# A change to a kernel

A Trainium2 kernel in raw Bass. Each change is traced through the code before it is run; then its result is given, and at the end why.

## The inputs

From the reference program:

~~~python
D_MODEL = 1024
BATCH = 1
SEQ = 512
DEPTH = 2
CHUNK = 64
Q_BLOCK = 128
N_A_LAYERS = DEPTH // 2
N_B_LAYERS = DEPTH - N_A_LAYERS
CONV_WIDTH = 31
D_FF = 4 * D_MODEL
N_HEADS = 8
QK_NOPE_DIM = 128
QK_ROPE_DIM = 64
QK_HEAD_DIM = QK_NOPE_DIM + QK_ROPE_DIM
V_HEAD_DIM = 128
Q_LORA_RANK = 384
KV_LORA_RANK = 256
ROPE_BASE = 10000.0
RMS_EPS = 1e-6
LN_EPS = 1e-5
DEPTH_2 = 1
DN_HEADS = 4
DN_HEAD_DIM = 128
DN_WIDTH = DN_HEADS * DN_HEAD_DIM
DN_QKV_WIDTH = 3 * DN_WIDTH
DN_CONV = 4
DN_CHUNK = 64
SWA_HEADS = 8
SWA_KV_HEADS = 2
SWA_HEAD_DIM = 64
SWA_GROUP = SWA_HEADS // SWA_KV_HEADS
SWA_WIDTH = SWA_HEADS * SWA_HEAD_DIM
SWA_KV_WIDTH = SWA_KV_HEADS * SWA_HEAD_DIM
WINDOW = 128
SWA_BLOCK = 128
REL_BUCKETS = 32
REL_MAX_DIST = 128
N_BRANCHES = 2
D_FF_2 = ((8 * D_MODEL // 3 + 255) // 256) * 256
D_IN = DN_QKV_WIDTH + DN_WIDTH + 2 * DN_HEADS + SWA_WIDTH + 2 * SWA_KV_WIDTH + N_BRANCHES * D_MODEL
EPS = 1e-6
_drawn_inputs = setup_inputs
def setup_inputs(seed=0):
    out = dict(first_inputs(seed))
    for name, value in second_inputs(seed + 1).items():
        if name != "x":
            out[name + "_2"] = value
    return out
def setup_inputs(seed=0):
    import zlib
    import numpy as np
    out = dict(_drawn_inputs(seed))
    spreads = {}
    factors = {'conv_b_pw1': 2.763,
     'conv_ln_b': 2.687,
     'mla_q_norm_g': 3.72,
     'attn_norm_2': 8.0,
     'dn_out_norm_2': 8.0,
     'swa_q_norm_2': 8.0,
     'swa_k_norm_2': 8.0,
     'swa_sinks_2': 200.0,
     'rel_bias_2': 23.291,
     'ffn_norm_2': 7.877}
    for name, (base, spread) in spreads.items():
        noise = np.random.default_rng([zlib.crc32(name.encode()), seed]).standard_normal(out[name].shape)
        drawn = base * np.exp(spread * noise) if base else spread * noise
        out[name] = __import__('jax').numpy.asarray(drawn.astype(out[name].dtype))
    for name, factor in factors.items():
        out[name] = (out[name] * factor).astype(out[name].dtype)
    return out
~~~

## The kernel

This version passes the check below. Parts that the changes do not touch are left out, as marked.

~~~python
import math
from contextlib import ExitStack
import concourse.bass as bass
from concourse import mybir
from concourse.alu_op_type import AluOpType as ALU
F32 = mybir.dt.float32
F32R = mybir.dt.float32r
ACT = mybir.ActivationFunctionType
AX_X = mybir.AxisListType.X
P = 128
SEQ = 512
TT = SEQ // P
D = 1024
DT = D // P
D_FF = 4096
FF_BLOCKS = D_FF // D
TAPS = 31
PAD = TAPS - 1
PE_TAPS, POOL_TAPS, POOL_LAST = 4, 8, 7
DVE_TAPS = TAPS - PE_TAPS - POOL_TAPS
LAST_TAPS = 5
EVENS, ODDS = (DVE_TAPS + 1) // 2, DVE_TAPS // 2
# ... lines 23 to 91 left out
def runs(first, last, breaks=()):
# ... lines 93 to 100 left out
def build(nc, A, out):
    ctx = ExitStack()
    with ctx:
        def sb(name, shape, dt=F32):
            return ctx.enter_context(nc.sbuf_tensor(name, shape, dt))
        def sem(name):
            return ctx.enter_context(nc.semaphore(name))
# ... lines 108 to 116 left out
        Z = sb("Z", [P, 16, SEQ])
        E = sb("E", [P, 6, SEQ])
        SQ = sb("SQ", [P, 2, SEQ])
        NT = sb("NT", [P, 2, SEQ])
        RS = sb("RS", [P, SEQ])
# ... lines 122 to 124 left out
        ps = ctx.enter_context(nc.psum_tensor("ps", [P, 8, SEQ], F32))
        SUMS, ROOT, SHIFT, REST_MEAN, SILU = 4, 5, 0, 3, (6, 7)
        SCORE, TURN, OUTPUT = (4, 5, 0, 1), (6, 2), (7, 3)
# ... lines 128 to 139 left out
        UW = SEQ + PAD
        U = Z[:, 0:9, :].rearrange("p a b -> p (a b)")[:, 0:DT * UW].rearrange("p (t n) -> p t n", n=UW)
        diag = [[Z[:, 9 + j, k * P:(k + 1) * P] for k in range(PE_TAPS)] for j in range(2)]
        last_diag = [Z[:, 11 + i // 4, i % 4 * P:(i % 4 + 1) * P] for i in range(LAST_TAPS)]
        pool_sum, TAP_BANK, ODD_BANK = (E[:, 0, :], E[:, 1, :]), (6, 7), (4, 5)
        product = [E[:, 2 + i % 4, :] for i in range(POOL_TAPS)]
# ... lines 146 to 154 left out
        UNIT_SCORE, UNIT_TURN, UNIT_OUT = (5, 4), 6, 7
        dn_square = (E[:, 5, :], RS[:, :])
# ... lines 157 to 178 left out
        state_wq = tuple(t.rearrange("p a n -> p (a n)") for t in (NT[:, 0:2, :], Y[:, 0:2, :]))
        state_w = tuple(by_quarter(t)[:, :, ::3, :] for t in (NT[:, 0:2, :], Y[:, 0:2, :]))
# ... lines 181 to 195 left out
        HALF = SEQ // 2
        TOK = (slice(0, HALF), slice(HALF, SEQ))
        sq_half = SQ[:, :, :].rearrange("p a (h n) -> p (a h) n", n=HALF)
        presum, PRE_SUMS = NT[:, 0, :], (6, 4, 6, 6, 6)
# ... lines 200 to 211 left out
        def bcast_heads(m):
            return m.unsqueeze(1).to_broadcast([P, DN_H, P])
        raw_loaded = [sem("raw_loaded_even"), sem("raw_loaded_odd")]
        hi_ready, lo_ready, chunk_done = sem("hi_ready"), sem("lo_ready"), sem("chunk_done")
        pair_free = [sem("pair_free_even"), sem("pair_free_odd")]
        ones_loaded, vecs_loaded, onehot_loaded = sem("ones_loaded"), sem("vecs_loaded"), sem("onehot_loaded")
        consts_loaded, x_loaded = sem("consts_loaded"), [sem(f"x_loaded_{i}") for i in range(DT // 2)]
        eps_ready, pads_zeroed, y_zeroed = sem("eps_ready"), sem("pads_zeroed"), sem("y_zeroed")
        dve_step, act_step = sem("dve_step"), sem("act_step")
        post_sq, post_added, evac_half, half_done, post_summed, post_root, scaled, resid_half = map(
            sem, ("post_sq", "post_added", "evac_half", "half_done", "post_summed", "post_root", "scaled",
                  "resid_half"))
        pre_hi, pre_lo, q_hi, q_lo, pre_sq, pre_added, pre_summed, pre_root = map(
            sem, ("pre_hi", "pre_lo", "q_hi", "q_lo", "pre_sq", "pre_added", "pre_summed", "pre_root"))
        squares_ready, squares_summed = sem("squares_ready"), sem("squares_summed")
        root_ready, root_read = sem("root_ready"), sem("root_read")
        split_hi, split_done = sem("split_hi"), sem("split_done")
        first_hi, first_lo, squares_added = sem("first_hi"), sem("first_lo"), sem("squares_added")
        out_hi, out_lo = sem("out_hi"), sem("out_lo")
        gate_ready, taps_done, conv_ready = sem("gate_ready"), sem("taps_done"), sem("conv_ready")
        diag_ready, pe_taps_done, products_scaled, products_added = map(
            sem, ("diag_ready", "pe_taps_done", "products_scaled", "products_added"))
        shift_summed, shift_ready, tile_shifted, products_shifted, rest_summed, rest_squared, var_ready, centred = map(
            sem, ("shift_summed", "shift_ready", "tile_shifted", "products_shifted", "rest_summed", "rest_squared", "var_ready",
                  "centred"))
        mean_ready, rest_centred = sem("mean_ready"), sem("rest_centred")
        hidden_sq, hidden_hi, hidden_ready = map(sem, ("hidden_sq", "hidden_hi", "hidden_ready"))
        out_stored = sem("out_stored")
        tables_loaded, rows_loaded = sem("tables_loaded"), sem("rows_loaded")
        rel_summed, rel_copied, rel_stored, bias_loaded, rel_ones = map(
            sem, ("rel_summed", "rel_copied", "rel_stored", "bias_loaded", "rel_ones"))
        rotated, roped = sem("rotated"), sem("roped")
        scores_ready, max_ready, probs_ready, probs_scaled, probs_turned, probs_back, pv_done = map(
            sem, ("scores_ready", "max_ready", "probs_ready", "probs_scaled", "probs_turned", "probs_back",
                  "pv_done"))
        slot_done, slot_free, z_free, dn_sq, dn_summed, dn_root, dn_normed = map(
            sem, ("slot_done", "slot_free", "z_free", "dn_sq", "dn_summed", "dn_root", "dn_normed"))
        ba_ready, softplus_in, softplus_out, decay_ready, decay_summed, decay_exps, beta_exp_ready = map(
            sem, ("ba_ready", "softplus_in", "softplus_out", "decay_ready", "decay_summed", "decay_exps",
                  "beta_exp_ready"))
        dn_taps_done, dn_silu_ready = sem("dn_taps_done"), sem("dn_silu_ready")
        spread_ready, rows_summed, products_ready, tokens_turned = map(
            sem, ("spread_ready", "rows_summed", "products_ready", "tokens_turned"))
        row_exp_ready, diffs_ready, decays_ready, a_ready, qk_ready, qe_ready, tok_ready = map(
            sem, ("row_exp_ready", "diffs_ready", "decays_ready", "a_ready", "qk_ready", "qe_ready", "tok_ready"))
        a_turned, at_ready, w_ready, w_copied, u_ready, u_copied = map(
            sem, ("a_turned", "at_ready", "w_ready", "w_copied", "u_ready", "u_copied"))
        level_p, level_m, level_q, level_x, level_turned, level_t, level_last, level_done = map(
            sem, ("level_p", "level_m", "level_q", "level_x", "level_turned", "level_t", "level_last", "level_done"))
        ws_ready, new_ready, sum_ready, o_ready, o_copied, state_ready, out_scaled, out_turned = map(
            sem, ("ws_ready", "new_ready", "sum_ready", "o_ready", "o_copied", "state_ready", "out_scaled", "out_turned"))
        merged_hi, gate_scaled, hidden_raw = map(sem, ("merged_hi", "gate_scaled", "hidden_raw"))
        z_ready = sem("z_ready")
        gated_ready, merged_ready, side_gate, side_clamped, side_gated, branch_stored, branch_loaded = map(
            sem, ("gated_ready", "merged_ready", "side_gate", "side_clamped", "side_gated", "branch_stored",
                  "branch_loaded"))
        block = ctx.enter_context(nc.Block())
        def tap(k, j, h=0):
            if isinstance(h, int):
                return vec("w_dw", k * DT + 2 * h + j)
            return PV[:, bass.ds(h * 2 + (VEC["w_dw"] + k * DT + j), 1)]
# ... lines 273 to 282 left out
        def weights_free(eng, c, h=0):
            if c >= DT + 2:
                eng.wait_ge(chunk_done, h * 2 + (c - 1))
            elif c >= 4:
# ... lines 287 to 295 left out
        def post_gain(i):
            name, at = (("mix_post", 0), ("ffn_post", 0), ("mix_post", DT), ("ffn_post", DT))[i]
            return lambda j: vec(name, at + j)
# ... lines 299 to 305 left out
        def rs_pair(tok=slice(0, SEQ)):
            return RS[:, tok].unsqueeze(1).to_broadcast([P, 2, tok.stop - tok.start])
# ... lines 308 to 322 left out
        def _(sp):
            def load(c, h=0):
# ... lines 325 to 328 left out
                dst = wraw[:, p, 0:w]
                if not isinstance(h, int):
                    src = src.rearrange("a p n -> p (a n)")
                sp.dma_start(dst, src).then_inc(raw_loaded[p], 16)
# ... lines 333 to 345 left out
            for c, n in runs(2, N_CHUNK, (START["pw2"] + 2, START["ffn_1"] + 4)
                              + tuple(range(START["ffn_0"] + 4, START["ffn_0"] + 5 + SW_H)) + tuple(range(START["side"] + 4, START["side"] + 13))):
                if START["side"] + 4 <= c < START["side"] + 12:
                    j = c - START["side"] - 4
                    emptied(sp, START["side"] + j)
                    sp.dma_start(branch_scratch.ap()[j], RS[:, :]).then_inc(branch_stored, 16)
# ... lines 352 to 361 left out
                if START["ffn_0"] + 4 <= c < START["ffn_0"] + 4 + SW_H:
                    sp.wait_ge(rel_copied, 1)
                    i = c - START["ffn_0"] - 4
                    sp.dma_start(rel_scratch.ap()[i:i + 1], rel_rows[i:i + 1, :].unsqueeze(1).to_broadcast(
# ... lines 366 to 381 left out
            for m in range(4):
                emptied(sp, N_CHUNK - 4 + m)
                sp.dma_start(out[:, 2 * m:2 * m + 2, :], resid[:, 2 * m:2 * m + 2, :]).then_inc(out_stored, 16)
            sp.wait_ge(out_stored, 64)
        @block.gpsimd
        def _(pool):
            def rest(c, h=0):
                p, w = c % 2, WIDTH[c]
                hi, lo = weights(c)
                pool.wait_ge(hi_ready, h * 2 + (c + 1))
                weights_free(pool, c, h)
                pool.tensor_tensor(lo[:, 0:w], wraw[:, p, 0:w], hi[:, 0:w], ALU.subtract).then_inc(lo_ready, 1)
            def add_products(j, n=POOL_TAPS):
                for i in range(1, n):
# ... lines 396 to 409 stand in the diff
            add_products(DT - 2)
            pool.wait_ge(shift_ready, 1)
            for j in range(3):
# ... lines 413 to 421 stand in the diff
            def out_rest():
                c = START["w_out"]
                p = c % 2
                pool.wait_ge(out_hi, 1)
                pool.wait_ge(chunk_done, c - 1)
                pool.tensor_tensor(wlo[:, p, 0:CW // 2], wraw[:, p, 0:CW // 2], whi[:, p, 0:CW // 2],
                                   ALU.subtract).then_inc(out_lo, 1)
                pool.wait_ge(hi_ready, c + 1)
                pool.tensor_tensor(wlo[:, p, CW // 2:CW], wraw[:, p, CW // 2:CW], whi[:, p, CW // 2:CW],
                                   ALU.subtract).then_inc(lo_ready, 1)
            for c, n in runs(DT + 2, N_CHUNK, [c + i for c in LAST for i in (0, 3)] +
                             [START["uq"] + 1, START["w_out"], START["w_out"] + 1, START["ffn_2"] + 3]):
                if c in BY_DVE:
                    continue
# ... lines 436 to 438 left out
                if n > 3:
                    with pool.Fori(0, n // 2) as h:
                        rest(c, h)
                        rest(c + 1, h)
                    if n % 2:
                        rest(c + n - 1)
                else:
                    for k in range(n):
                        rest(c + k)
        @block.scalar
        def _(act):
# ... lines 450 to 454 left out
            def head(c, h=0):
                if isinstance(h, int) and c + 2 * h >= N_CHUNK:
                    return
                p = c % 2
                w = WIDTH[c + 2 * h] if isinstance(h, int) else CW
                act.wait_ge(raw_loaded[p], h * 16 + 16 * (c // 2 + 1))
                weights_free(act, c, h)
                act.activation(weights(c)[0][:, 0:w], wraw[:, p, 0:w], ACT.Copy).then_inc(hi_ready, 1)
            def square(stage, src, j=0):
                at = SQUARES0[stage] + j
                if at >= 2:
                    act.wait_ge(squares_summed, at - 1)
                act.activation(SQ[:, at % 2, :], src, ACT.Square).then_inc(squares_ready, 1)
# ... lines 468 to 479 left out
            def split_heads(name, dst, n=8, j0=0):
                for j in range(j0, j0 + n):
                    act.wait_ge(root_read, READS0[name] + j + 1)
                    act.activation(dst(j), NT[:, (SPLIT0[name] + j) % 2, :], ACT.Copy).then_inc(split_hi, 1)
            def root_table():
                act.preload_act_table_set("natural_log_exp_and_others")
            def boundary(i):
# ... lines 487 to 499 left out
                def high(s, j, half):
                    (name, at, hi, _), hi_sem, _, _ = pre_norms(i)[s]
                    act.wait_ge(resid_half, DT * i + DT // 2 * half + j // 2 + 1)
                    act.activation(hi[:, j, TOK[half]], resid[:, j, TOK[half]], ACT.Copy,
                                   scale=vec(name, at + j)).then_inc(hi_sem, 1)
# ... lines 505 to 509 left out
                for m in range(2):
                    c = last - 3 + m
                    head(c + 2)
# ... lines 513 to 517 left out
                    if m == 0 and i == MIX0:
                        act.wait_ge(rel_summed, 1)
                        act.activation(rel_rows, ps[0:SW_H, 6, 0:RELW], ACT.Copy).then_inc(rel_copied, 1)
# ... lines 521 to 524 left out
                head(last + 1)
# ... lines 526 to 528 left out
                head(last + 2)
# ... lines 530 to 539 left out
                if i == FFN0:
                    for j in range(DT):
                        high(1, j, 1)
                    head(last + 3)
                pre_squares(1)
            def pre_root_of(i):
# ... lines 546 to 548 left out
                act.activation(RS[:, :], sums, ACT.Exp, scale=-0.5).then_inc(pre_root, 1)
# ... lines 550 to 557 left out
            def first_weights(c, half):
# ... lines 559 to 561 left out
                return act.activation(whi[:, c, w], wraw[:, c, w], ACT.Copy)
# ... lines 563 to 574 left out
            def tap_weights(j):
                if j >= 2:
                    act.wait_ge(pe_taps_done, j - 1)
                for k in range(PE_TAPS):
                    ins = act.activation(diag[j % 2][k], ident, ACT.Copy, scale=tap(k, j))
                ins.then_inc(diag_ready, 1)
            def sigmoid(j):
                multiplied(act, c0 + j)
                act.activation(SQ[:, j % 2, :], ps[:, 2 * (j % 2) + 1, :], ACT.Sigmoid,
                               bias=vec("b_pw1", DT + j)).then_inc(gate_ready, 1)
            def conv_products(j, n=POOL_TAPS):
                gated(act, j)
                for i in range(n):
                    if i >= 4:
                        act.wait_ge(products_added, j * (POOL_TAPS - 1) + max(1, i - 4))
                    elif i == 0 and j:
# ... lines 591 to 604 stand in the diff
                if j == DT - 1:
                    act.wait_ge(shift_summed, 1)
                    step(act.activation(ps[:, SHIFT, :], ps[:, SHIFT, :], ACT.Copy, scale=1.0 / P))
                    act.activation(RS[:, :], ps[:, SHIFT, :], ACT.Copy).then_inc(shift_ready, 1)
                sigmoid(j)
                conv_products(j, POOL_LAST if j == DT - 1 else POOL_TAPS)
            root_table()
            for j in range(DT):
                if j < DT - 1:
                    act.wait_ge(tile_shifted, j + 1)
                else:
                    act.wait_ge(conv_ready, DT)
                square("ln", Y[:, j, :], j)
            act.wait_ge(rest_summed, 1)
            act.activation(NT[:, 0, :], ps[:, REST_MEAN, :], ACT.Square, scale=1.0 / D).then_inc(rest_squared, 1)
            act.activation(RS[:, :], ps[:, REST_MEAN, :], ACT.Copy, scale=1.0 / D).then_inc(mean_ready, 1)
            act.wait_ge(var_ready, 1)
            step(act.activation(ps[:, ROOT, :], ps[:, SUMS, :], ACT.Ln, bias=eps_ln))
            act.activation(ps[:, ROOT, :], ps[:, ROOT, :], ACT.Exp, scale=-0.5).then_inc(root_ready, 1)
            base = SPLIT0["ln"]
            for j in range(DT):
                act.wait_ge(root_read, READS0["ln"] + j + 1)
                if j >= 2:
                    act.wait_ge(split_done, base + j - 1)
                step(act.activation(ps[:, SILU[j % 2], :], Y[:, j, :], ACT.Silu,
                                    scale=vec("ln_g", j), bias=vec("ln_b", j)))
                act.activation(hh[:, j, :], ps[:, SILU[j % 2], :], ACT.Copy).then_inc(split_hi, 1)
# ... lines 632 to 634 left out
            def ffn(layer):
                c0 = START[f"ffn_{layer}"]
                def block_of(b, n=8):
                    for j in range(n):
# ... lines 639 to 641 left out
                        if j < 4:
                            emptied(act, c, b * 4)
                            if first and j == 1:
                                head(c + 2)
# ... lines 646 to 650 left out
                        if not (first and j < 2):
                            head(c + 2, b * 4)
                head(c0 + 2)
# ... lines 654 to 660 left out
            def copy_pair(c, dst):
                multiplied(act, c)
                act.activation(dst, ps[:, pair(c):pair(c) + 2, :], ACT.Copy).then_inc(pair_free[c % 2], 1)
# ... lines 664 to 668 left out
            head(c0 + 3)
# ... lines 670 to 673 left out
            head(c0 + 4)
# ... lines 675 to 678 left out
            head(c + 2)
            square("q", E[:, 5, :], 2)
            copy_pair(c + 1, Z[:, 2:4, :])
            head(c + 3)
            root("q", Q_LORA, eps_rms)
            split_heads("q", lambda j: xh[:, 2 + j, :], 2)
            head(c + 4)
# ... lines 686 to 689 left out
            head(c + 5)
            for m in range(6):
                copy_pair(START["uq"] + m, (SQ[:, :, :], rope_raw)[m] if m < 2 else Y[:, 2 * m - 4:2 * m - 2, :])
                head(START["uq"] + m + 2)
            act.wait_ge(roped, 5)
            for m in range(4):
                c = START["uv"] + m
                multiplied(act, c)
                act.activation(V[:, :, m * 256:(m + 1) * 256],
                               ps[:, pair(c):pair(c) + 2, :].rearrange("p b (t n) -> p (b t) n", n=256),
                               ACT.Copy).then_inc(pair_free[c % 2], 1)
                if m < 2:
                    head(c + 2)
            def half_head(c, half):
# ... lines 704 to 707 left out
                ins = act.activation(whi[:, p, w], wraw[:, p, w], ACT.Copy)
                if half:
                    ins.then_inc(hi_ready, 1)
            def attend(n_keys, scale, group, dst):
                def back(it):
# ... lines 713 to 716 left out
                    act.activation(SQ[:, it % 2, 0:nk], ps[:, TURN[it % 2], 0:nk], ACT.Copy).then_inc(probs_back, 1)
                def output(g):
                    act.wait_ge(pv_done, group * (g + 1))
                    act.activation(dst(g), ps[:, OUTPUT[g % 2], :], ACT.Copy).then_inc(split_hi, 1)
# ... lines 721 to 737 left out
            head(START["sq"] + 1)
# ... lines 739 to 744 left out
            head(START["sv_ba"])
# ... lines 746 to 750 left out
            head(START["qkv"])
# ... lines 752 to 759 left out
            act.activation(sv_tok.rearrange("p (b t n) -> p b t n", t=2, n=P), sv_ba[:, :, :, 0:P],
                           ACT.Copy).then_inc(pair_free[c % 2], 1)
# ... lines 762 to 769 left out
            def decays():
                act.wait_ge(decay_summed, 1)
                act.activation(cols("cum"), ps[:, STAT, 0:16], ACT.Copy)
                act.activation(cols("rev_exp"), ps[:, STAT, 16:32], ACT.Exp)
                act.activation(cum_exp, ps[:, STAT, 0:16], ACT.Exp).then_inc(decay_exps, 1)
            def unit_exps(u):
# ... lines 776 to 779 left out
                for h in range(2):
                    at = ps[:, UNIT_SCORE[u % 2], h * 2 * P:h * 2 * P + unit_keys(u)]
                    ins = act.activation(at, at, ACT.Exp, bias=unit_col("neg_max", u, h),
                                         accum_out=unit_col("row_sum", u, h))
                ins.then_inc(probs_ready, 1)
            def unit_back(u):
# ... lines 786 to 788 left out
                act.activation(unit_halves(SQ[:, u % 2, :], u), unit_halves(ps[:, UNIT_TURN, :], u),
                               ACT.Copy).then_inc(probs_back, 1)
            def unit_output(j):
                act.wait_ge(pv_done, UNIT0 + 4 * (j + 1))
                act.activation(hh[:, 4 + j, :], ps[:, UNIT_OUT, :], ACT.Copy).then_inc(split_hi, 1)
            def z_copy(s):
# ... lines 795 to 799 left out
                act.activation(Z[:, s, :], ps[:, slot_bank(s), :], ACT.Copy).then_inc(
# ... lines 801 to 812 left out
            head(START["qkv"] + 1)
# ... lines 814 to 818 left out
            for s in range(1, SLOTS):
# ... lines 820 to 823 left out
                if s % 2 == 0:
                    head(slot_chunk(s) + 1)
# ... lines 826 to 844 left out
            def copy_out(n):
                r = other_rows(n)
                act.wait_ge(o_ready, n + 1)
                act.activation(out_tile(n // 2)[r], by_head(ps[r, WS, :]), ACT.Copy).then_inc(o_copied, 1)
            def norm_out(t):
# ... lines 850 to 857 left out
                for h in range(DN_H):
                    ins = act.activation(out_tile(t)[:, h, :], out_tile(t)[:, h, :], ACT.Copy,
                                         scale=col("ba", DN_H * t + h))
                ins.then_inc(out_scaled, 1)
            def side_sigmoid(j):
                act.wait_ge(side_clamped, j + 1)
                step(act.activation(RS[:, :], RS[:, :], ACT.Exp, scale=-1.0))
                step(act.activation(RS[:, :], RS[:, :], ACT.Ln, bias=1.0))
                act.activation(RS[:, :], RS[:, :], ACT.Exp, scale=-1.0).then_inc(side_gated, 1)
            def level_copy(t, lv):
                for g in range(2):
                    act.wait_ge(level_turned, 8 * t + 2 * lv + g - 1)
                    act.activation(inverse[g][:, HALF:SEQ], ps[:, LEVEL_Q[g], HALF:SEQ], ACT.Copy).then_inc(level_t, 1)
            for t in range(TT):
# ... lines 872 to 876 left out
                head(START["side"] + 2 * t + 1)
# ... lines 878 to 881 left out
                for h in range(DN_H):
                    k, hp = DN_H * t + h, slice(h * P, (h + 1) * P)
                    act.activation(kbe[:, hp], ps[:, K_TOK, hp], ACT.Copy, scale=col("beta_exp", k))
                    act.activation(k_rev(t)[:, h, :], ps[:, K_TOK, hp], ACT.Copy, scale=col("rev_exp", k))
                    ins = act.activation(vb_u(t)[:, h, :], ps[:, V_TOK, hp], ACT.Copy, scale=col("beta", k))
# ... lines 887 to 890 left out
                act.activation(a_turn, ps[:, A_TURN, :], ACT.Copy).then_inc(at_ready, 1)
# ... lines 892 to 896 left out
                head(START["side"] + 2 * t + 2)
# ... lines 898 to 903 left out
                act.activation(state_w[par], by_chunk(ps[:, W_BANK, :]), ACT.Copy).then_inc(w_copied, 1)
                act.wait_ge(u_ready, t + 1)
                act.activation(vb_u(t), by_head(ps[:, U_BANK, :]), ACT.Copy).then_inc(u_copied, 1)
            head(START["side"] + 2 * TT + 1)
# ... lines 908 to 911 left out
            def merge_gates(m):
# ... lines 913 to 916 left out
                head(c + 2)
            def out_weights():
# ... lines 919 to 921 left out
                act.activation(whi[:, p, 0:CW // 2], wraw[:, p, 0:CW // 2], ACT.Copy).then_inc(out_hi, 1)
                act.activation(whi[:, p, CW // 2:CW], wraw[:, p, CW // 2:CW], ACT.Copy).then_inc(hi_ready, 1)
            merge_gates(0)
            for i in range(DN_H):
                act.wait_ge(gated_ready, i + 1)
                act.activation(hh[:, 4 + i, :], ps[:, OUT_TURN + i, :], ACT.Copy).then_inc(split_hi, 1)
# ... lines 928 to 930 left out
            for m in range(4):
                c = START["dn"] + m
                multiplied(act, c)
                if m < 2:
                    head(c + 2)
# ... lines 936 to 938 left out
                act.activation(xh[:, 2 * m:2 * m + 2, :], ps[:, pair(c):pair(c) + 2, :], ACT.Copy).then_inc(merged_hi, 1)
                if m == 3:
                    head(c + 2)
            root_table()
            def out_boundary():
                last = LAST[OUT]
                (name, at, hi, _), hi_sem, _, _ = pre_norms(OUT)[0]
# ... lines 946 to 950 left out
                def high(j, half):
                    added(j // 2, half)
                    act.activation(hi[:, j, TOK[half]], resid[:, j, TOK[half]], ACT.Copy,
                                   scale=vec(name, at + j)).then_inc(hi_sem, 1)
# ... lines 955 to 957 left out
                for m in range(2):
                    head(last - 1 + m)
# ... lines 960 to 967 left out
                head(last + 1)
                added(2, 1)
                pre_square(2, TOK[1])
                head(last + 2)
# ... lines 972 to 976 left out
            head(START["ffn_2"] + 2)
            for c0, n, k0 in gated_blocks():
                for j in range(n):
# ... lines 980 to 983 left out
                    if c > START["ffn_2"]:
                        head(c + 2)
                    act.wait_ge(hidden_raw, k0 + j + 1)
                    act.activation(in_form(c, hh[:, j, :]), value, ACT.Copy).then_inc(hidden_hi, 1)
                for j in range(n, n + 4):
                    multiplied(act, c0 + j)
                    head(c0 + j + 2)
        @block.vector
        def _(dve):
# ... lines 993 to 999 left out
            def norm_split(name, src, gain, hi, lo, n=8, between=None, ahead_of_last_low=None):
# ... lines 1001 to 1004 left out
                def rest(j):
                    dve.wait_ge(split_hi, base + j + 1)
                    dve.tensor_tensor(lo(j), NT[:, (base + j) % 2, :], hi(j), ALU.subtract).then_inc(split_done, 1)
                for j in range(n):
# ... lines 1009 to 1012 left out
                    dve.scalar_tensor_tensor(out=NT[:, (base + j) % 2, :], in0=src(j), scalar=gain(j),
                                             in1=ps[:, ROOT, :], op0=ALU.mult, op1=ALU.mult).then_inc(root_read, 1)
                    if j:
                        rest(j - 1)
                if ahead_of_last_low:
                    ahead_of_last_low()
                rest(n - 1)
            def weights_low(c):
# ... lines 1021 to 1024 left out
                dve.tensor_tensor(wlo[:, p, 0:w], wraw[:, p, 0:w], whi[:, p, 0:w], ALU.subtract).then_inc(lo_ready, 1)
            def boundary(i, full, evacuate):
# ... lines 1027 to 1041 left out
                def low(s, j, half):
                    (name, at, hi, lo), hi_sem, lo_sem, base = pre_norms(i)[s]
                    dve.wait_ge(hi_sem, base + DT * half + j + 1)
                    dve.scalar_tensor_tensor(out=lo[:, j, TOK[half]], in0=resid[:, j, TOK[half]], scalar=vec(name, at + j),
                                             in1=hi[:, j, TOK[half]], op0=ALU.mult,
                                             op1=ALU.subtract).then_inc(lo_sem, 1)
                for m in range(2):
# ... lines 1049 to 1053 left out
                    ins = dve.tensor_tensor(NT[:, m, :], SQ[:, 0, :], SQ[:, 1, :], ALU.add)
                    if m:
                        step(ins)
                        ins = dve.tensor_tensor(presum, NT[:, 0, :], NT[:, 1, :], ALU.add)
# ... lines 1058 to 1129 left out
            def first_weights_low(c, w, ready, done):
                ready()
                dve.tensor_tensor(wlo[:, c, w], wraw[:, c, w], whi[:, c, w], ALU.subtract).then_inc(done, 1)
            def between_splits(j):
                if j == 0:
                    first_weights_low(0, slice(0, CW // 2), lambda: dve.wait_ge(first_hi, 1), first_lo)
                if j == 3:
                    first_weights_low(0, slice(CW // 2, CW), lambda: dve.wait_ge(hi_ready, 1), lo_ready)
            norm_split("mix0_pre", lambda j: resid[:, j, :], lambda j: vec("mix_pre", j),
                       lambda j: xh[:, j, :], lambda j: xl[:, j, :], between=between_splits)
            first_weights_low(1, slice(0, CW), lambda: dve.wait_ge(hi_ready, 2), lo_ready)
            def gate(j, h=0):
                dve.wait_ge(gate_ready, h * 2 + (j + 1))
                at = j % 2
                if isinstance(h, int):
                    dst, bias_ = U[:, 2 * h + j:2 * h + j + 1, PAD:UW], vec("b_pw1", 2 * h + j)
                else:
                    dst, bias_ = U[:, bass.ds(h * 2 + j, 1), PAD:UW], PV[:, bass.ds(h * 2 + (VEC["b_pw1"] + j), 1)]
                dve.scalar_tensor_tensor(out=dst, in0=ps[:, 2 * at:2 * at + 1, :], scalar=bias_,
                                         in1=SQ[:, at:at + 1, :], op0=ALU.add, op1=ALU.mult).then_inc(pair_free[at], 1)
            def tap_add(j, h, chain, m, done, taps=DVE_TAPS, shifted_sum=False):
                at = j % 2
                acc = ps[:, (TAP_BANK, ODD_BANK)[chain][at]:(TAP_BANK, ODD_BANK)[chain][at] + 1, :]
                even = (taps + 1) // 2
                k = TAPS - taps + (2 * m + chain if taps == DVE_TAPS else even * chain + m)
                x = shifted(k, j, h)
                if isinstance(h, int):
                    x = x.unsqueeze(1)
                was = acc
                if m:
                    dve.wait_ge(taps_done, done)
                elif chain == 0:
# ... lines 1162 to 1171 stand in the diff
            def tile_sum(j, h, done):
                at = j % 2
                dve.wait_ge(taps_done, done)
                t = 2 * h + j if isinstance(h, int) else h * 2 + j
                summed = Y[:, t:t + 1, :] if isinstance(h, int) else Y[:, bass.ds(t, 1), :]
                b_dw = vec("b_dw", t) if isinstance(h, int) else PV[:, bass.ds(h * 2 + (VEC["b_dw"] + j), 1)]
                dve.scalar_tensor_tensor(out=summed, in0=ps[:, TAP_BANK[at]:TAP_BANK[at] + 1, :],
                                         in1=NT[:, at:at + 1, :], op0=ALU.add, op1=ALU.add,
                                         scalar=b_dw).then_inc(conv_ready, 1)
            def end_and_begin(j, h, n):
                for m in range(EVENS // 2):
                    tap_add(j - 1, h, 1, ODDS - EVENS // 2 + m, n + (2 * m - 1))
                    tap_add(j, h, 0, m, n + 2 * m)
                tile_sum(j - 1, h, n + EVENS - 1)
            def middle(j, h, n, first, last):
                for m in range(first, last):
                    tap_add(j, h, 0, EVENS // 2 + m, n + max(2 * m - 1, 0))
                    if m < ODDS - EVENS // 2:
                        tap_add(j, h, 1, m, n + 2 * m)
            gate(0)
            for m in range(EVENS - 1):
                tap_add(0, 0, 0, m, m)
            gate(1)
            begun = EVENS + ODDS - EVENS // 2
            for m in range(ODDS - EVENS // 2):
                tap_add(0, 0, 1, m, EVENS - 1 + m)
            tap_add(0, 0, 0, EVENS - 1, EVENS - 1)
            with dve.Fori(0, DT // 2 - 1) as h:
                for j in range(1, 3):
                    n = h * (2 * DVE_TAPS) + (begun + (j - 1) * DVE_TAPS)
                    end_and_begin(j, h, n)
                    middle(j, h, n + EVENS, 0, 1)
                    gate(j + 1, h)
                    middle(j, h, n + EVENS, 1, EVENS // 2)
            j, h, left = 1, DT // 2 - 1, TAPS - PE_TAPS - POOL_LAST - LAST_TAPS
            n = begun + (DT - 2) * DVE_TAPS
            for m in range(EVENS // 2):
                tap_add(0, h, 1, ODDS - EVENS // 2 + m, n + m - (m == 0))
            n += EVENS // 2
            tile_sum(0, h, n)
            tap_add(1, h, 0, 0, n, left)
            for m in range(left // 2):
                tap_add(1, h, 0, m + 1, n + max(2 * m, 1), left)
                tap_add(1, h, 1, m, n + 2 * m + 1, left, True)
            tile_sum(1, h, n + left)
            def centre(j):
                dve.scalar_tensor_tensor(out=Y[:, j, :], in0=ps[:, REST_MEAN, :], scalar=-1.0 / D, in1=Y[:, j, :],
                                         op0=ALU.mult, op1=ALU.add).then_inc(centred, 1)
            dve.wait_ge(rest_squared, 1)
            dve.wait_ge(squares_summed, SQUARES0["ln"] + DT)
            dve.scalar_tensor_tensor(out=ps[:, SUMS, :], in0=ps[:, SUMS, :], scalar=1.0 / D, in1=NT[:, 0, :],
                                     op0=ALU.mult, op1=ALU.subtract).then_inc(var_ready, 1)
            dve.wait_ge(mean_ready, 1)
            centre(0)
            centre(1)
            take_root("ln")
            for j in range(DT + 1):
                if j < DT:
                    if j < DT // 2:
                        dve.wait_ge(centred, j + 1)
                    else:
                        dve.wait_ge(rest_centred, j - DT // 2 + 1)
# ... lines 1234 to 1236 left out
                if j >= 1:
                    dve.wait_ge(split_hi, SPLIT0["ln"] + j)
                    dve.tensor_tensor(hl[:, j - 1, :], ps[:, SILU[(j - 1) % 2], :], hh[:, j - 1, :],
                                      ALU.subtract).then_inc(split_done, 1)
# ... lines 1241 to 1263 left out
            def ffn(layer):
                c0 = START[f"ffn_{layer}"]
                def block_of(b, n=8):
                    for j in range(n):
# ... lines 1268 to 1270 left out
                        if j < 4:
# ... lines 1272 to 1282 left out
                            dve.tensor_tensor(hl[:, 2 * j:2 * j + 2, :], Z[:, 4 + 2 * p:6 + 2 * p, :],
                                              hh[:, 2 * j:2 * j + 2, :], ALU.subtract).then_inc(hidden_ready, 1)
# ... lines 1285 to 1304 left out
            def normed_halves(c, dst):
                multiplied(dve, c)
                for half in range(2):
                    ins = dve.tensor_tensor(dst[:, :, TOK[half]], half_bank(c, half), rs_pair(TOK[half]), ALU.mult)
                ins.then_inc(pair_free[c % 2], 1)
            def normed_pair(c, dst, bank=None):
                multiplied(dve, c)
                at = pair(c) if bank is None else bank
                dve.tensor_tensor(dst, ps[:, at:at + 2, :], rs_pair(), ALU.mult).then_inc(pair_free[c % 2], 1)
# ... lines 1314 to 1329 left out
            def rope(r, src, dsts):
                dve.wait_ge(rotated, r + 1)
                step(dve.tensor_tensor(NT[:, 0, :], ps[:, 6 + r % 2, :], sin_t, ALU.mult))
                step(dve.tensor_tensor(NT[:, 1, :], src, cos_t, ALU.mult))
                for n, (dst, p) in enumerate(dsts):
                    ins = dve.tensor_tensor(dst, NT[p, 0, :], NT[p, 1, :], ALU.add)
# ... lines 1336 to 1342 left out
            def attend(n_keys, group, name):
                def output(g):
                    dve.wait_ge(split_hi, SPLIT0[name] + g + 1)
                    dve.tensor_tensor(hl[:, g, :], ps[:, OUTPUT[g % 2], :], hh[:, g, :],
                                      ALU.subtract).then_inc(split_done, 1)
# ... lines 1348 to 1351 left out
                def scale_probs(n):
# ... lines 1353 to 1358 left out
                    dve.tensor_scalar(NT[:, n % 2, 0:nb], ps[:, SCORE[n % 4], 0:nb], col("row_sum", kb),
                                      None, ALU.mult).then_inc(probs_scaled, 1)
                for it in range(34):
# ... lines 1362 to 1382 left out
                    if before:
# ... lines 1384 to 1387 left out
                        dve.tensor_scalar(NT[:, it % 2, 0:nb], ps[:, SCORE[(it - 2) % 4], 0:nb], col("row_sum", kb),
# ... lines 1389 to 1403 left out
            def all_tiles(name):
                return cols(name).unsqueeze(1).to_broadcast([P, TT, DN_H])
# ... lines 1406 to 1432 left out
            def unit_finish(u):
# ... lines 1434 to 1441 left out
                dve.tensor_tensor(unit_halves(NT[:, u % 2, :], u), unit_halves(ps[:, UNIT_SCORE[u % 2], :], u),
                                  unit_col("row_sum", u, 0, 2).unsqueeze(2).to_broadcast([P, 2, unit_keys(u)]),
                                  ALU.mult).then_inc(probs_scaled, 1)
            def unit_low(j):
                dve.wait_ge(split_hi, SPLIT0["swa"] + j + 1)
                dve.tensor_tensor(hl[:, 4 + j, :], ps[:, UNIT_OUT, :], hh[:, 4 + j, :],
                                  ALU.subtract).then_inc(split_done, 1)
            def dn_tap(s, back):
                c = slot_chunk(s)
                w = vec("dn_conv", 12 * (DN_TAPS - 1 - back) + s)
                src, dst = ps[:, slot_bank(s), 0:SEQ - back], Z[:, s, back:SEQ]
                if back:
                    dve.wait_ge(dn_taps_done, 3 * s + back)
                    ins = dve.scalar_tensor_tensor(out=dst, in0=src, scalar=w, in1=dst, op0=ALU.mult, op1=ALU.add)
                else:
# ... lines 1457 to 1460 left out
                    ins = dve.tensor_scalar(dst, src, w, None, ALU.mult)
# ... lines 1462 to 1474 left out
            dve.tensor_tensor(by_bank("dt_in"), sv_ba[:, :, :, P + DN_H:P + 2 * DN_H],
                              cols("dt_bias").unsqueeze(1).unsqueeze(1).to_broadcast([P, 2, 2, DN_H]),
# ... lines 1477 to 1507 left out
            def spread_decay(t):
                k0 = COLS["decay"][0] + DN_H * t
                dve.tensor_copy(by_head(spread), small[:, k0:k0 + DN_H].unsqueeze(2)
# ... lines 1511 to 1516 left out
            def new_values(n):
# ... lines 1518 to 1521 left out
                dve.tensor_tensor(by_head(v_new[n % 2][r, :]), vb_u(n // 2)[r], by_head(ps[r, WS, :]),
                                  ALU.subtract).then_inc(new_ready, 1)
# ... lines 1524 to 1539 left out
            def clamp_gate(j):
# ... lines 1541 to 1543 left out
                dve.tensor_scalar(RS[:, :], ps[:, SIDE_GATE, :], -80.0, None, ALU.max).then_inc(side_clamped, 1)
            def branch_term(j):
# ... lines 1546 to 1548 left out
                dve.tensor_tensor(RS[:, :], ps[:, SIDE_TERM, :], RS[:, :], ALU.mult).then_inc(pair_free[c % 2], 1)
            for t in range(TT):
# ... lines 1551 to 1556 left out
                for h in range(DN_H):
                    hp = slice(h * P, (h + 1) * P)
                    dve.scalar_tensor_tensor(out=a_mat[:, hp], in0=ps[:, ROWS, hp], scalar=col("cum", DN_H * t + h),
                                             in1=const("decay_mask"), op0=ALU.subtract, op1=ALU.add)
                    ins = dve.scalar_tensor_tensor(out=qk[par][:, hp].rearrange("p (e c) -> p e c", e=2),
                                                   in0=chunks_turned(ps[:, ROWS, hp]), scalar=col("cum", DN_H * t + h),
                                                   in1=chunks_turned(const("decay_mask_t")), op0=ALU.subtract, op1=ALU.add)
# ... lines 1564 to 1580 left out
                dve.tensor_tensor(Y[:, 6:8, 0:HALF].rearrange("p g (h n) -> p g h n", n=P),
                                  ident.unsqueeze(1).unsqueeze(1).to_broadcast([P, 2, 2, P]),
                                  level_mask.rearrange("p (g h n) -> p g h n", g=2, n=P), ALU.subtract)
# ... lines 1584 to 1586 left out
                dve.tensor_tensor(Y[:, 6:8, HALF:SEQ].rearrange("p g (h n) -> p g h n", n=P),
                                  ident.unsqueeze(1).unsqueeze(1).to_broadcast([P, 2, 2, P]),
                                  turn_mask.rearrange("p (g h n) -> p g h n", g=2, n=P), ALU.subtract).then_inc(level_x, 2)
# ... lines 1590 to 1592 left out
                for lv in range(1, 6):
                    mask = const("inv_mask")[:, lv * P:(lv + 1) * P].unsqueeze(1).to_broadcast([P, 2, P])
# ... lines 1595 to 1601 left out
                    for g in range(2):
                        if lv < 5:
                            part, done = slice(0, HALF), level_x
                            dve.wait_ge(level_q, 8 * t + 2 * lv + g - 1)
                        else:
                            part, done = slice(HALF, SEQ), level_done
                            dve.wait_ge(level_last, 2 * t + g + 1)
                        dve.tensor_tensor(inverse[g][:, part], inverse[g][:, part], ps[:, LEVEL_Q[g], part],
                                          ALU.subtract).then_inc(done, 1)
# ... lines 1611 to 1625 left out
            def gated_rest(i):
                dve.wait_ge(split_hi, SPLIT0["dn"] + i + 1)
                dve.tensor_tensor(hl[:, 4 + i, :], ps[:, OUT_TURN + i, :], hh[:, 4 + i, :],
                                  ALU.subtract).then_inc(split_done, 1)
# ... lines 1630 to 1638 left out
            for m in range(4):
# ... lines 1640 to 1647 left out
                dve.tensor_tensor(xl[:, 2 * m:2 * m + 2, :], term, xh[:, 2 * m:2 * m + 2, :],
                                  ALU.subtract).then_inc(pair_free[p], 1)
# ... lines 1650 to 1653 left out
            def out_boundary():
                last = LAST[OUT]
                (name, at, hi, lo), hi_sem, lo_sem, base = pre_norms(OUT)[0]
# ... lines 1657 to 1665 left out
                def low(j, half):
                    dve.wait_ge(hi_sem, base + DT * half + j + 1)
                    dve.scalar_tensor_tensor(out=lo[:, j, TOK[half]], in0=resid[:, j, TOK[half]], scalar=vec(name, at + j),
                                             in1=hi[:, j, TOK[half]], op0=ALU.mult,
                                             op1=ALU.subtract).then_inc(lo_sem, 1)
# ... lines 1671 to 1693 left out
            for c0, n, k0 in gated_blocks():
                for j in range(n):
                    c = c0 + j
                    gate, value = gate_and_value(c)
                    root, scaled_value = in_form(c, RS[:, :]), in_form(c, Z[:, 2 + c % 2, :])
# ... lines 1699 to 1706 left out
                    dve.tensor_tensor(in_form(c, hl[:, j, :]), value, in_form(c, hh[:, j, :]),
                                      ALU.subtract).then_inc(pair_free[c % 2], 1)
# ... lines 1709 to 1711 left out
        def _(pe):
# ... lines 1713 to 1751 left out
            def project_half(c, half, hi, lo, need=None, second=None, second_need=None, midway=None):
# ... lines 1753 to 1772 left out
                elif c in LAST or c + 1 in LAST:
# ... lines 1774 to 1808 left out
            def project_tokens(c, k_tiles, n_out, need=None, hooks={}):
# ... lines 1810 to 1812 left out
                for t in range(TT):
                    dst = ps[:, 2 * p + t // per_bank, (t % per_bank) * n_out:(t % per_bank + 1) * n_out]
                    if t in hooks:
                        hooks[t]()
                    for k in range(k_tiles):
                        if need and t == 0:
                            need(k)
                        for q, (xt, wt) in enumerate(((xh, whi), (xh, wlo), (xl, whi))):
                            ins = pe.matmul(dst, xt[:, k, t * P:(t + 1) * P], wt[:, p, k * n_out:(k + 1) * n_out],
# ... lines 1822 to 1835 left out
            def taps(j, h=0, more=0):
                at = j % 2
# ... lines 1838 to 1841 left out
                diags = [(k, diag[at][k]) for k in range(PE_TAPS)]
                diags += [(PE_TAPS + POOL_LAST + i, last_diag[i]) for i in range(more)]
                for n, (k, w) in enumerate(diags):
                    ins = pe.matmul(ps[:, TAP_BANK[at], :], w, shifted(k, j, h), start=n == 0,
# ... lines 1846 to 1861 left out
            def rest_square(j):
                at = SQUARES0["ln"] + j
                pe.wait_ge(squares_ready, at + 1)
                pe.matmul(ps[:, SUMS, :], ones, SQ[:, at % 2, :], start=j == 0, stop=j == DT - 1).then_inc(squares_summed, 1)
# ... lines 1866 to 1930 left out
            def attend(n_keys, group, name, score, values):
# ... lines 1932 to 1947 left out
                def times_values(it):
# ... lines 1949 to 1953 left out
                    dst, lhs = values(it, ps[:, OUTPUT[g % 2], :])
# ... lines 1955 to 1988 left out
            def unit_turn(u):
# ... lines 1990 to 1992 left out
                for h in range(2):
                    for b in range(unit_keys(u) // P):
                        at = slice((2 * h + b) * P, (2 * h + b + 1) * P)
# ... lines 1996 to 2032 left out
            def slot(s, hooks):
# ... lines 2034 to 2036 left out
                was = s - 3
# ... lines 2038 to 2041 left out
                if 3 <= s < SLOTS - 1:
                    if was % 2:
                        emptied(pe, slot_chunk(was))
                    else:
                        pe.wait_ge(slot_free, was // 2 + 1)
# ... lines 2047 to 2398 left out
~~~

## The check

Each version is built for the chip and then run in the instruction-level simulator with its race detector on. The run must end, and the outputs must be finite and agree with the reference within bounds. A version can fail by a data race, a semaphore race, a deadlock, NaN or inf, wrong values, a read of memory that it has not written, or a refusal by the build. The simulator fills memory that was never written with NaN and refuses most reads of bytes that still belong to an earlier tile.

## Change 1, to the kernel above

~~~diff
--- before.py
+++ after.py
@@ -396,14 +396,14 @@
                     pool.wait_ge(products_scaled, j * POOL_TAPS + i + 1)
                     if i > 1:
                         pool.wait_ge(products_added, j * (POOL_TAPS - 1) + i - 1)
-                    pool.tensor_tensor(pool_sum[j % 2], product[0] if i == 1 else pool_sum[j % 2], product[i],
+                    dst = ps[:, ODD_BANK[j % 2], :] if i == POOL_TAPS - 1 else pool_sum[j % 2]
+                    pool.tensor_tensor(dst, product[0] if i == 1 else pool_sum[j % 2], product[i],
                                        ALU.add).then_inc(products_added, 1)
             pool.wait_ge(lo_ready, 2)
             rest(2)
-            rest(3)
             for j in range(DT - 2):
                 add_products(j)
-                rest(4 + j)
+                rest(3 + j)
             def shift(j):
                 pool.wait_ge(conv_ready, j + 1)
                 pool.tensor_tensor(Y[:, j, :], Y[:, j, :], RS[:, :], ALU.subtract).then_inc(tile_shifted, 1)
@@ -413,9 +413,10 @@
                 shift(j)
             add_products(DT - 1, POOL_LAST)
             pool.wait_ge(products_added, (DT - 1) * (POOL_TAPS - 1) + POOL_LAST - 1)
-            pool.tensor_tensor(pool_sum[1], pool_sum[1], RS[:, :], ALU.subtract).then_inc(products_shifted, 1)
+            pool.tensor_tensor(ps[:, ODD_BANK[1], :], pool_sum[1], RS[:, :], ALU.subtract).then_inc(products_shifted, 1)
             for j in range(3, DT - 1):
                 shift(j)
+            rest(DT + 1)
             pool.wait_ge(mean_ready, 1)
             for j in range(DT // 2, DT):
                 pool.tensor_tensor(Y[:, j, :], Y[:, j, :], RS[:, :], ALU.subtract).then_inc(rest_centred, 1)
@@ -591,14 +592,13 @@
                         act.wait_ge(products_added, j * (POOL_TAPS - 1))
                     act.activation(product[i], shifted(PE_TAPS + i, j), ACT.Copy,
                                    scale=tap(PE_TAPS + i, j)).then_inc(products_scaled, 1)
-                    if i == 3 and j < DT - 2:
-                        head(c0 + j + 4)
+                    if i == 3 and j < DT - 1:
+                        head(c0 + j + 3)
             tap_weights(0)
             tap_weights(1)
             for i in range(LAST_TAPS):
                 act.activation(last_diag[i], ident, ACT.Copy, scale=tap(PE_TAPS + POOL_LAST + i, DT - 1))
             head(c0 + 2)
-            head(c0 + 3)
             for j in range(DT):
                 if j >= 2:
                     tap_weights(j)
@@ -1162,10 +1162,8 @@
                     dve.wait_ge(pe_taps_done, h * 2 + (j + 1))
                 elif shifted_sum:
                     dve.wait_ge(products_shifted, 1)
-                    was = pool_sum[at].unsqueeze(1)
                 else:
                     dve.wait_ge(products_added, h * (2 * POOL_TAPS - 2) + (j + 1) * (POOL_TAPS - 1))
-                    was = pool_sum[at].unsqueeze(1)
                 last = chain and m == taps - even - 1
                 dve.scalar_tensor_tensor(out=NT[:, at:at + 1, :] if last else acc, in0=x, scalar=tap(k, j, h), in1=was,
                                          op0=ALU.mult, op1=ALU.add).then_inc(taps_done, 1)
~~~

### Trace

1. The hunks in order.
   - Hunk 1, `add_products` on the pool queue: the destination becomes `dst = ps[:, ODD_BANK[j % 2], :] if i == POOL_TAPS - 1 else pool_sum[j % 2]`. It touches PSUM banks 4 and 5 and `products_added`. `rest(3)` before the loop is dropped, and `rest(4 + j)` becomes `rest(3 + j)`. It touches `wlo`, `hi_ready`, `lo_ready`.
   - Hunk 2, pool: the shifted sum is written to `ps[:, ODD_BANK[1], :]` (bank 5) instead of `pool_sum[1]`. `rest(DT + 1)` is added after the shifts.
   - Hunk 3, scalar: `head(c0 + j + 4)` for `j < DT - 2` becomes `head(c0 + j + 3)` for `j < DT - 1`, and `head(c0 + 3)` is dropped. It touches `whi`, `hi_ready`.
   - Hunk 4, vector `tap_add`: both lines `was = pool_sum[at].unsqueeze(1)` go, so the first tap of the odd chain reads `was = acc`, bank 4 or 5.

2. Engine of the new write. The block is `@block.gpsimd` with `def _(pool)`, so `pool.tensor_tensor` is a GpSimd instruction. `ps` is `nc.psum_tensor("ps", [P, 8, SEQ], F32)`. `ODD_BANK` is `(4, 5)` from `TAP_BANK, ODD_BANK = (6, 7), (4, 5)`. In `add_products(j)` with the default `n=POOL_TAPS`, which is 8, `i` runs 1..7 and `i == POOL_TAPS - 1` is true at `i = 7`. For j = 0 the seventh add has `dst = ps[:, 4, :]`; for j = 1 it is `ps[:, 5, :]`; for j = 6 bank 4 again. So the operand is a PSUM operand on GpSimd, reached with certainty at j = 0.

3. Is a GpSimd write to PSUM legal? The Trainium skill's PSUM page states that GpSimd can neither read nor write PSUM, and that any GpSimd instruction with a PSUM operand fails the back end's verifier. Could the rule bear on reads alone? No, since the engine table on that page marks both directions as unavailable, and the port count it gives for POOL is 0 write and 0 read. Could `pool` name another engine? The block decorator fixes it as gpsimd. The suspicion holds: seven instructions for j = 0..6 carry the illegal output.

4. The last tile. `add_products(DT - 1, POOL_LAST)` has n = 7, so `i` runs 1..6 and never equals 7. Its sum stays in `pool_sum[1]`, in SBUF. Then `pool.tensor_tensor(ps[:, ODD_BANK[1], :], pool_sum[1], RS[:, :], ALU.subtract)` writes bank 5 from GpSimd. This is an eighth instruction with the same fault.

5. Data flow on the vector side, the engine rule aside. For chain 1, m = 0, `acc = ps[:, (4, 5)[at]:..., :]` has shape [P, 1, SEQ], and `was = acc` is set before the branches. `pool_sum[at].unsqueeze(1)` had the same shape [P, 1, SEQ]. The vector waits `products_added >= (j + 1) * 7`: for j = 0 that is 7, the count after the seventh add. For j = 7 `shifted_sum` is True and `products_shifted >= 1` covers the bank 5 write. Values would therefore arrive in the right place. With `in0=x` in SBUF and `in1=was` in PSUM there is one PSUM tensor input, which is within the one-input rule for VectorE.

6. Write after read on the odd bank. Tile j + 2 writes the bank that tile j's odd chain uses. For j = 2, the seventh add overwrites bank 4; tile 0's odd chain must be finished by then. Formerly the pool wrote `pool_sum[0]`, which only the chain's first tap read. Which wait holds the pool now? `products_scaled` for j = 2 comes after `gated(act, j)`, and the body of that helper is left out. `sigmoid(2)` precedes `conv_products(2)`; the vector's `gate(2)` stands in `middle`'s surroundings for j = 1, after `end_and_begin(1, h, n)`, which issues tile 0's last odd taps and `tile_sum(0)`. If `gated` waits on that gate, tile 0's odd taps were issued before it, and `tile_sum` waits `taps_done` at n + EVENS - 1. With EVENS = 10 and ODDS = 9, begun is 10 + 9 - 5 = 14, so this wait is for 23. The `taps_done` chain covers all of tile 0's taps, 19, plus part of tile 1's. The ordering is plausible, and the deciding line is omitted, so no finding rests here.

7. Low weight chunks. Before: `rest(2)`, `rest(3)`, then `rest(4)`..`rest(9)` for j = 0..5, i.e. up to DT + 1 = 9. After: `rest(2)`, then `rest(3)`..`rest(8)`, then `rest(9)` by `rest(DT + 1)`. The later runs begin at DT + 2 = 10, so each of the chunks 2 to 9 has exactly one `rest` and `lo_ready` keeps its total.

8. High weight chunks. Before: `head(c0 + 2)`, `head(c0 + 3)`, then `head(c0 + 4)`..`head(c0 + 9)` for j = 0..5. After: `head(c0 + 2)`, then `head(c0 + 3)`..`head(c0 + 9)` for j = 0..6. The set and order are the same, so `hi_ready` counts hold.

9. Does the later issue make a cycle? Chunk 3's head is now inside `conv_products(0)`, at i = 3. The first four products wait on no current-tile add, as `i >= 4` guards that wait. On the pool, `add_products(0)` at i = 7 needs `products_scaled >= 8`, and the eighth product comes after `head(3)` and a `products_added` wait of max(1, 3) = 3 at i = 7. Then `rest(3)` needs `hi_ready >= 4`, given by that head. Matmul of chunk 3 follows, whose results `sigmoid(3)` needs at tile 3; `rest(3)` is done after tile 0. At the tail, `rest(9)` sits after `shift(6)`, before `mean_ready`; `head(9)` is issued in `conv_products(6)`, ahead of `squares`. The `rest_centred` work waits on `mean_ready`, which does not depend on the `lo_ready` increment of `rest(9)` in the printed lines. `weights_free` for c = 9 takes the `c >= 4` branch, whose body is omitted, as is PE's project order. No cycle shows.

10. Weighing. The reordering of heads and rests keeps its counts, and the printed waits cover the new vector read. The GpSimd outputs in PSUM, seven adds and one subtract, are illegal on every schedule and are met while the kernel is being built, before any simulated race or value could appear. The bank reuse of step 6 stays open and comes later in any case. The forecast is that the build refuses the kernel for a GpSimd instruction with a PSUM operand.

Verdict before the run: the build refuses it (chance of passing: 2 in 100).

### Result

The version was refused by the build.

~~~text
ValueError: I-540 (InstTensorTensor): outs[0], tensor 'ps', is in PSUM, which the Pool engine (nc.gpsimd) cannot read or write, and the compiler refuses it. Issue this instruction on nc.vector or nc.scalar, or give it a tensor in SBUF
  line 2394, in kernel: build(nc, A, out)
  line 386, in build: @block.gpsimd
  line 405, in _: add_products(j)
  line 400, in add_products: pool.tensor_tensor(dst, product[0] if i == 1 else pool_sum[j % 2], product[i],
~~~

## Why change 1 failed

Another version passed the same check. Against the failing version (the hunks that bear on the fault; 2 others are left out):

~~~diff
--- before.py
+++ after.py
@@ -234,7 +234,7 @@
         shift_summed, shift_ready, tile_shifted, products_shifted, rest_summed, rest_squared, var_ready, centred = map(
             sem, ("shift_summed", "shift_ready", "tile_shifted", "products_shifted", "rest_summed", "rest_squared", "var_ready",
                   "centred"))
-        mean_ready, rest_centred = sem("mean_ready"), sem("rest_centred")
+        mean_ready, rest_centred, products_banked = sem("mean_ready"), sem("rest_centred"), sem("products_banked")
         hidden_sq, hidden_hi, hidden_ready = map(sem, ("hidden_sq", "hidden_hi", "hidden_ready"))
         out_stored = sem("out_stored")
         tables_loaded, rows_loaded = sem("tables_loaded"), sem("rows_loaded")
@@ -396,8 +396,7 @@
                     pool.wait_ge(products_scaled, j * POOL_TAPS + i + 1)
                     if i > 1:
                         pool.wait_ge(products_added, j * (POOL_TAPS - 1) + i - 1)
-                    dst = ps[:, ODD_BANK[j % 2], :] if i == POOL_TAPS - 1 else pool_sum[j % 2]
-                    pool.tensor_tensor(dst, product[0] if i == 1 else pool_sum[j % 2], product[i],
+                    pool.tensor_tensor(pool_sum[j % 2], product[0] if i == 1 else pool_sum[j % 2], product[i],
                                        ALU.add).then_inc(products_added, 1)
             pool.wait_ge(lo_ready, 2)
             rest(2)
@@ -413,7 +412,7 @@
                 shift(j)
             add_products(DT - 1, POOL_LAST)
             pool.wait_ge(products_added, (DT - 1) * (POOL_TAPS - 1) + POOL_LAST - 1)
-            pool.tensor_tensor(ps[:, ODD_BANK[1], :], pool_sum[1], RS[:, :], ALU.subtract).then_inc(products_shifted, 1)
+            pool.tensor_tensor(pool_sum[1], pool_sum[1], RS[:, :], ALU.subtract).then_inc(products_shifted, 1)
             for j in range(3, DT - 1):
                 shift(j)
             rest(DT + 1)
@@ -608,6 +607,11 @@
                     act.activation(RS[:, :], ps[:, SHIFT, :], ACT.Copy).then_inc(shift_ready, 1)
                 sigmoid(j)
                 conv_products(j, POOL_LAST if j == DT - 1 else POOL_TAPS)
+                if j == DT - 1:
+                    act.wait_ge(products_shifted, 1)
+                else:
+                    act.wait_ge(products_added, (j + 1) * (POOL_TAPS - 1))
+                act.activation(ps[:, ODD_BANK[j % 2], :], pool_sum[j % 2], ACT.Copy).then_inc(products_banked, 1)
             root_table()
             for j in range(DT):
                 if j < DT - 1:
@@ -1155,17 +1159,14 @@
                 x = shifted(k, j, h)
                 if isinstance(h, int):
                     x = x.unsqueeze(1)
-                was = acc
                 if m:
                     dve.wait_ge(taps_done, done)
                 elif chain == 0:
                     dve.wait_ge(pe_taps_done, h * 2 + (j + 1))
-                elif shifted_sum:
-                    dve.wait_ge(products_shifted, 1)
                 else:
-                    dve.wait_ge(products_added, h * (2 * POOL_TAPS - 2) + (j + 1) * (POOL_TAPS - 1))
+                    dve.wait_ge(products_banked, h * 2 + (j + 1))
                 last = chain and m == taps - even - 1
-                dve.scalar_tensor_tensor(out=NT[:, at:at + 1, :] if last else acc, in0=x, scalar=tap(k, j, h), in1=was,
+                dve.scalar_tensor_tensor(out=NT[:, at:at + 1, :] if last else acc, in0=x, scalar=tap(k, j, h), in1=acc,
                                          op0=ALU.mult, op1=ALU.add).then_inc(taps_done, 1)
             def tile_sum(j, h, done):
                 at = j % 2
~~~

The kernel fails on an engine rule, before anything runs. In `@block.gpsimd`, `add_products` sets `dst = ps[:, ODD_BANK[j % 2], :]` at `i == POOL_TAPS - 1`, that is i = 7, and passes it as the output of `pool.tensor_tensor`. `ps` comes from `nc.psum_tensor`. The first such output is at j = 0, bank 4, and the message names that call, with `outs[0]` in PSUM, as I-540. Seven calls (j = 0..6) carry it, and the shifted sum written to `ps[:, ODD_BANK[1], :]` is an eighth.

The rule that decides is that GpSimd can neither read nor write PSUM. The message states it, and so does the Trainium skill's PSUM page.

The repair cures the cause. The Pool outputs return to `pool_sum`, and `act.activation(ps[:, ODD_BANK[j % 2], :], pool_sum[j % 2], ACT.Copy)` moves each sum into PSUM on ScalarE, which may write it. That copy waits on `products_added`, or on `products_shifted` for the last tile, and raises the new `products_banked`. The odd chain's first tap now waits on that semaphore and reads `acc`.

On a chip. The build refuses this version, so no program exists and nothing reaches a chip.

The trace in hindsight. Steps 2 and 3 decided it, with step 4 adding the eighth instruction. The recount agrees: seven adds plus one subtract, begun = 10 + 9 - 5 = 14, and the `tile_sum` wait 14 + 9 = 23.

Step 6 left the reuse of the odd bank open, because the body of `gated` is left out. The passing version keeps that reuse, with ScalarE as the writer, and passes; the Pool ordering itself was not run. Step 9 rested partly on the omitted `c >= 4` branch and the PE order. No printed hunk of the repair touches the moved `head` and `rest` calls. Two hunks are left out, so the pass supports finding no cycle there only as far as those leave the calls alone.

To carry over. When a change redirects an instruction's output to another memory, check the issuing engine's access to that memory before its ordering. A GpSimd instruction with a PSUM operand is refused however well it is synchronised.
